# A change to a kernel

A Trainium2 kernel in Tile. Each change is traced through the code before it is run; then its result is given, and at the end why.

## The inputs

From the reference program:

~~~python
D_MODEL = 1024
BATCH = 1
SEQ = 256
DEPTH = 1
D_PLE = 256
RWKV_WIDTH = D_MODEL // 2
RWKV_HEAD = 64
RWKV_HEADS = RWKV_WIDTH // RWKV_HEAD
DECAY_LORA = 64
AAA_LORA = 64
GATE_LORA = 128
GN_EPS = RWKV_HEAD * 1e-5
DIFF_WIDTH = D_MODEL // 2
DIFF_HEADS = 4
DIFF_HEAD_DIM = DIFF_WIDTH // DIFF_HEADS // 2
SUBLN_EPS = 1e-5
Q_BLOCK = 128
D_FF = 4 * D_MODEL
NORM_EPS = 1e-6
RWKV_COLS = 3 * RWKV_WIDTH + DECAY_LORA + AAA_LORA + GATE_LORA
ATTN_COLS = 3 * DIFF_WIDTH
GATE_COLS = 2 * D_MODEL
IN_COLS = RWKV_COLS + ATTN_COLS + GATE_COLS
DEPTH_2 = 2
HEAD_DIM = 64
N_HEADS = D_MODEL // HEAD_DIM
D_MIX = N_HEADS * HEAD_DIM
H_A = N_HEADS // 2
H_B = N_HEADS - H_A
H_C = N_HEADS // 2
H_D = N_HEADS - H_C
D_FF_2 = 256 * ((8 * D_MODEL + 3 * 256 - 1) // (3 * 256))
FFN_RES_WEIGHT = 0.5
MOBA_BLOCK = 256
MOBA_TOPK = 3
MOBA_Q_BLOCK = 64
DILATED_BRANCHES = ((128, 1), (512, 4), (2048, 16))
ROPE_THETA = 10000.0
RMS_EPS = 1e-6
N_EVEN = (DEPTH_2 + 1) // 2
def setup_inputs(seed=0):
    out = dict(first_inputs(seed))
    for name, value in second_inputs(seed + 1).items():
        if name != "x":
            out[name + "_2"] = value
    return out
def setup_inputs(seed=0):
    import zlib
    import numpy as np
    out = dict(_drawn_inputs(seed))
    spreads = {}
    factors = {'rwkv_w2': 8.0,
     'rwkv_a0': 3.825,
     'rwkv_a2': 4.428,
     'rwkv_k_k': 7.146,
     'rwkv_k_a': 3.362,
     'rwkv_lnx_w': 3.559,
     'rwkv_lnx_b': 8.0,
     'lam_k1': 2.771,
     'lam_k2': 4.343,
     'norm_ple_g': 8.0,
     'norm_ffn1_2': 4.858,
     'norm_mix_2': 3.583,
     'g_q_b_2': 8.0,
     'g_k_b_2': 8.0,
     'b_f_2': 3.969,
     'g_q_c_2': 8.0,
     'g_k_c_2': 22.07,
     'g_q_d_2': 24.315,
     'g_k_d_2': 23.197,
     'norm_ffn2_2': 5.701}
    for name, (base, spread) in spreads.items():
        noise = np.random.default_rng([zlib.crc32(name.encode()), seed]).standard_normal(out[name].shape)
        drawn = base * np.exp(spread * noise) if base else spread * noise
        out[name] = jnp.asarray(drawn.astype(out[name].dtype))
    for name, factor in factors.items():
        out[name] = (out[name] * factor).astype(out[name].dtype)
    return out
~~~

## The kernel

This version passes the check below. Parts that the changes do not touch are left out, as marked.

~~~python
from contextlib import ExitStack
import concourse.bass as bass
import concourse.tile as tile
from concourse import mybir
from concourse._compat import with_exitstack
F32 = mybir.dt.float32
F32R = mybir.dt.float32r
BF16 = mybir.dt.bfloat16
I32 = mybir.dt.int32
U8 = mybir.dt.uint8
AF = mybir.ActivationFunctionType
ALU = mybir.AluOpType
AX = mybir.AxisListType
PSUM = bass.MemoryType.PSUM
SEQ = 256
D = 1024
DFF2 = 2816
FF_CHUNKS = [512, 512, 512, 256, 512, 512]
NEG = -1.0e30
KAPPA = 0.6065306597126334
LAMBDA_INIT = 0.8 - 0.6 * 1.0
_C = {}
_o = 0
# ... lines 24 to 35 stand in the diff
    def put(name, a):
        o, w = _C[name]
        c[:, o:o + w] = a
    p = np.arange(128)
    put("ident", np.eye(128))
    put("bones", (p[:, None] // 64 == p[None, :] // 64))
    put("hsel", (p[:, None] // 64 == np.arange(2)[None, :]))
    q = p % 64
    t = np.arange(64)
    z, u = p % 32, np.arange(32)
    put("i32", z[:, None] == u[None, :])
    put("gmask", np.concatenate([q[:, None] < t[None, :], q[:, None] <= t[None, :]], 1))
    a, b = z[:, None], u[None, :]
    put("up4", (a < b) & (a // 4 == b // 4))
    put("lvl", np.concatenate([(a // m % 2 == 1) & (a // (2 * m) == b // (2 * m)) & (b // m % 2 == 0) for m in (4, 8, 16)], 1))
    put("reset", np.broadcast_to((np.arange(256) % 64 != 0)[None, :], (128, 256)))
    put("tril", p[:, None] <= p[None, :])
# ... lines 53 to 66 stand in the diff
    sn = np.sin(ang.astype(np.float64)).astype(np.float32)
    cos = np.concatenate([cs, cs], 1).reshape(2, 128, 64)
    sin = np.concatenate([-sn, sn], 1).reshape(2, 128, 64)
# ... lines 70 to 75 stand in the diff
class Side(Mark):
    def __init__(self, gen):
        Mark.__init__(self)
        self.gen, self.due, self.wait = gen, 0.0, ()
class Weave:
    def __init__(self):
        self.t, self.sides = 0.0, []
        self.credit, self.share, self.most = 0.0, 1.2, 1.0
    def earn(self, us):
        self.credit = min(self.most, self.credit + us * self.share)
    def due(self, s):
        at = s.due
        for m in s.wait:
# ... lines 89 to 92 left out
    def step(self, s):
# ... lines 94 to 103 left out
        s.wait, s.due = (), self.t
        if isinstance(v, float):
            s.due += v
        else:
            s.wait = tuple(v)
    def finish(self, m, lat):
        m.done, m.at = True, self.t + lat
    def spawn(self, gen):
        s = Side(gen)
        self.step(s)
        if not s.done:
            self.sides.append(s)
        return s
    def pump(self, free=False):
# ... lines 118 to 133 left out
class Slots:
    def __init__(self, W, pool, tag, shape, n):
        self.W, self.pool, self.tag, self.shape = W, pool, tag, shape
        self.free = [(0.0, i) for i in range(n)]
    def pop(self):
        at, i = min(self.free)
        self.free.remove((at, i))
        self.W.t = max(self.W.t, at)
        return i, self.pool.tile(self.shape, F32, name=self.tag, tag=f"{self.tag}{i}", bufs=1)
    def put(self, i, lat):
        self.free.append((self.W.t + lat, i))
    def get(self, keep=lambda: 0):
        while len(self.free) <= keep() or min(self.free)[0] > self.W.t:
            yield 0.2
        return self.pop()
    def take(self):
        self.W.until(lambda: self.free)
        return self.pop()
class Ker:
    def __init__(self, ctx, tc, d):
# ... lines 154 to 156 left out
        self.W = Weave()
        self.const = ctx.enter_context(tc.tile_pool(name="const", bufs=1))
        self.xp = ctx.enter_context(tc.tile_pool(name="xp", bufs=1))
        self.act = ctx.enter_context(tc.tile_pool(name="act", bufs=2))
        self.ps = ctx.enter_context(tc.tile_pool(name="ps", bufs=1, space=PSUM))
        self.banks = Slots(self.W, self.ps, "b", [128, 512], 8)
        self.quota, self.held = 2, 0
        self.x = [self.xp.tile([128, D], F32, name=f"x{t}") for t in range(2)]
        self.pre = None
    def make_ident(self):
# ... lines 167 to 174 stand in the diff
        return i, t
    def drop(self, b, lat=1.0):
        self.held -= 1
# ... lines 178 to 186 stand in the diff
        for s in lhsT.shape[1:]:
            m *= s
        if rhs.dtype == F32:
# ... lines 190 to 196 stand in the diff
        self.nc.tensor.transpose(out=out, in_=src, identity=self.ident)
    def mm3(self, out, lhs, rhs, first, last):
        t = self.W.t
        self.mm(out, lhs[0], rhs[0], first, False)
        self.mm(out, lhs[0], rhs[1], False, False)
        self.mm(out, lhs[1], rhs[0], False, last)
        self.W.earn(self.W.t - t)
        self.W.pump()
    def cst(self, name, a=0, w=None):
        o, n = _C[name]
        w = n if w is None else w
        return self.d["consts"][:, o + a:o + a + w]
    def ctile(self, pool, name):
# ... lines 210 to 224 stand in the diff
        return t
    def open_weights(self, ctx, src, index, raw_bufs, hl_bufs):
        self.unit = unit = UNIT
        self.wsrc, self.index = src, index
        self.rawp = ctx.enter_context(self.tc.tile_pool(name=f"raw{unit}", bufs=raw_bufs))
        self.hls = [(ctx.enter_context(self.tc.tile_pool(name=f"hl{unit}", bufs=hl_bufs)), hl_bufs)]
        self.turn = 0
    def more_weights(self, ctx, bufs):
        self.hls.append((ctx.enter_context(self.tc.tile_pool(name="hlx", bufs=bufs)), bufs))
    def wunit(self, src):
        nc = self.nc
        n = src.shape[1]
# ... lines 237 to 250 left out
        per = min(kt, self.unit // n)
# ... lines 252 to 262 left out
    def act_pinned(self, **kw):
        with self.tc.issue_after(self.pre):
            self.nc.scalar.activation(**kw)
# ... lines 266 to 274 left out
        for _ in range(3):
# ... lines 276 to 285 left out
        self.act_pinned(out=y, in_=m, func=AF.Ln)
        self.act_pinned(out=y, in_=y, func=AF.Exp, scale=-0.5)
# ... lines 288 to 291 left out
    def square(self, x, s, ss, scale=D ** -0.5):
# ... lines 293 to 306 left out
    def flip_side(self, src, hi, lo, lat, wait=()):
        def gen():
            if wait:
                yield wait
# ... lines 311 to 316 left out
    def mlp(self, pool, hT, names, i, chunks, kind, res, after):
        nc, W = self.nc, self.W
        self.quota = 6
        acc = {}
        held = []
        nw = len(names) - 1
        for ci, w in enumerate(chunks):
            kt = w // 128
            ws = [self.wblock((n, i, ci)) for n in names[:-1]]
# ... lines 326 to 342 left out
            if 1 <= ci < len(chunks) - 1:
                for t in range(2):
                    self.down(acc, t, held[:1], res)
                held = held[1:]
        for t in range(2):
            self.down(acc, t, held, res, after)
    def down(self, acc, t, held, res, after=None):
# ... lines 350 to 355 left out
        for s, i in todo:
            a, wd, k = steps[i]
            th, tl = self.W.need(a)
            c = slice(s * 512, s * 512 + 512)
# ... lines 360 to 362 left out
            if end:
                x = self.x[t][:, c]
                self.nc.vector.scalar_tensor_tensor(out=x, in0=p, scalar=res, in1=x, op0=ALU.mult, op1=ALU.add)
                self.drop(acc[t, s], 1.5)
                after(t, s)
    def attn_consts(self, pool, layer):
        nc = self.nc
        A = self.A = {"causal": self.bf_const(pool, "causal")}
        if layer == 0:
            A["stick"] = self.bf_const(pool, "stick")
            A["nsuf"] = self.ctile(pool, "nsuf")
            A["nones"] = self.ctile(pool, "nones")
            gains = {2: ("g_q_b_2", "g_k_b_2"), 3: ("g_q_b_2", "g_k_b_2")}
        else:
            A["tril"] = self.ctile(pool, "tril")
            A["ones"] = self.ctile(pool, "ones")
            A["dmask"] = self.bf_const(pool, "dmask")
            A["dcnt"] = self.bf_const(pool, "dcnt")
            gains = {0: ("g_q_c_2", "g_k_c_2"), 1: ("g_q_c_2", "g_k_c_2"), 2: ("g_q_d_2", "g_k_d_2"), 3: ("g_q_d_2", "g_k_d_2")}
        made = {}
        for g, pair in gains.items():
            if pair not in made:
                r = pool.tile([128, 2, 64], F32, name="grow", tag=f"grow{len(made)}", bufs=1)
                for i, n in enumerate(pair):
                    nc.sync.dma_start(out=r[:, i], in_=self.d[n].to_broadcast([128, 64]))
                nc.vector.tensor_scalar(out=r[:, 0], in0=r[:, 0], scalar1=0.125, scalar2=None, op0=ALU.mult)
                made[pair] = r
        self.gain = {g: made[pair] for g, pair in gains.items()}
        if layer == 1:
            self.fbias = pool.tile([128, 8], F32, name="fbias", tag="fbias", bufs=1)
            nc.sync.dma_start(out=self.fbias, in_=self.d["b_f_2"].to_broadcast([128, 8]))
# ... lines 394 to 400 stand in the diff
            gc = pool.tile([128, 2, 64], F32, name="gc", tag=f"gc{t}", bufs=1)
            gs = pool.tile([128, 2, 64], F32, name="gs", tag=f"gs{t}", bufs=1)
            for i in range(2):
                nc.vector.tensor_tensor(out=gc[:, i], in0=r[:, i], in1=cos, op=ALU.mult)
                nc.vector.tensor_tensor(out=gs[:, i, 0:32], in0=r[:, i, 32:64], in1=sin[:, 0:32], op=ALU.mult)
                nc.vector.tensor_tensor(out=gs[:, i, 32:64], in0=r[:, i, 0:32], in1=sin[:, 32:64], op=ALU.mult)
            self.rope.append((gc, gs))
    def qk_norm(self, pool, p, t, ms, rope, gain, out):
        nc = self.nc
        sq = pool.tile([128, 512], F32, name="sq", tag="sq", bufs=2)
        nc.scalar.activation(out=sq, in_=p, func=AF.Square, scale=0.125)
        ss = pool.tile([128, 8], F32, name="qss", tag="qss")
        nc.vector.tensor_reduce(out=ss, in_=sq.rearrange("p (h d) -> p h d", d=64), axis=AX.X, op=ALU.add)
        nc.vector.scalar_tensor_tensor(out=ss, in0=ms.to_broadcast([128, 8]), scalar=1e-6, in1=ss, op0=ALU.mult, op1=ALU.add)
        r = self.rsqrt_pinned(pool, ss, 8, "q")
        qn = pool.tile([128, 512], F32, name="qn", tag="qn", bufs=2)
        v8 = lambda x: x.rearrange("p (h d) -> p h d", d=64)
        nc.vector.tensor_tensor(out=v8(qn), in0=v8(p), in1=r.unsqueeze(2).to_broadcast([128, 8, 64]), op=ALU.mult)
        pair = lambda x: x.rearrange("p (i h) d -> p i h d", i=2)
        bc = lambda a: a.unsqueeze(2).to_broadcast([128, 2, 4, a.shape[2]])
# ... lines 421 to 429 left out
        nc.vector.tensor_tensor(out=o, in0=o, in1=b, op=ALU.add)
    def forget_sums(self, pool, ps, hT):
        nc = self.nc
        lf = []
        for t in range(2):
            x = pool.tile([128, 8], F32, name="fx", tag="fx")
            nc.vector.scalar_tensor_tensor(out=x, in0=ps(t), scalar=hT[t].r, in1=self.fbias, op0=ALU.mult, op1=ALU.add)
            e = pool.tile([128, 8], F32, name="fe", tag="fe")
            nc.scalar.activation(out=e, in_=x, func=AF.Abs)
            self.act_pinned(out=e, in_=e, func=AF.Exp, scale=-1.0)
# ... lines 440 to 458 left out
    def qk_side(self, pool, kind, g, t, b, hT, qkT):
        nc = self.nc
        p = b[1]
        tok = slice(t * 128, t * 128 + 128)
# ... lines 463 to 468 left out
        elif kind == "forget":
            qa = qk.rearrange("p (h d) -> p h d", d=66)
            self.qk_norm(pool, p, t, hT.m, False, self.gain[g], qa[:, :, 0:64])
            self.sdrop(b, 5.5)
            one = self.A["ones"][:, 0:4]
# ... lines 474 to 480 left out
            for j in range(2):
                tb = yield from self.sbank()
# ... lines 483 to 485 left out
                nc.scalar.activation(out=qkT[j][0:66, :, tok], in_=tr.rearrange("p (a b) -> p a b", b=128), func=AF.Copy)
                self.sdrop(tb)
            self.w2.put(i, 0.0)
            return 0.8
        else:
            self.qk_norm(pool, p, t, hT.m, True, None, qk[:, :512].rearrange("p (h d) -> p h d", d=64))
            self.sdrop(b, 5.5)
            yield 8.5
        tb = yield from self.sbank()
        for k in range(4):
            self.tr(tb[1][:, k * 128:(k + 1) * 128], qk[:, k * 128:(k + 1) * 128])
        nc.scalar.activation(out=qkT[0][:, :, tok], in_=tb[1].rearrange("p (a b) -> p a b", b=128), func=AF.Copy)
        self.sdrop(tb)
        self.w2.put(i, 0.0)
        return 0.8
    def out_side(self, o, dst):
        b = yield from self.sbank()
        for k in range(2):
            self.tr(b[1][:, k * 128:(k + 1) * 128], o[:, k * 128:(k + 1) * 128])
        dst(b[1][:, :256].rearrange("p (a b) -> p a b", b=128))
        self.sdrop(b, 1.6)
    def softmax_side(self, pool, t, wait, lhs, rhs, vm, mask, cnt, dst):
        nc = self.nc
# ... lines 509 to 529 stand in the diff
                if cnt is None:
                    self.act_pinned(out=pp[:, i, :nk], in_=s[:, i, :nk], func=AF.Exp, bias=m[:, i:i + 1], accum_out=l[:, h:h + 1])
                else:
# ... lines 533 to 539 stand in the diff
        pts = []
        for j in range(0, len(blocks), 4):
            k, w = yield from self.w2.get()
            pts.append(k)
            sb = w[:, :512].rearrange("p (a b) -> p a b", b=128)
            tb = yield from self.sbank()
            for i, (h, b) in enumerate(blocks[j:j + 4]):
                self.tr(tb[1][:, i * 128:(i + 1) * 128], P[h][:, b * 128:(b + 1) * 128])
                PT[h, b] = sb[:, i]
            nc.scalar.activation(out=sb, in_=tb[1].rearrange("p (a b) -> p a b", b=128), func=AF.Copy)
            self.sdrop(tb)
            self.w2.put(held.pop(0), 0.0)
        for i in held:
            self.w2.put(i, 0.0)
        rl = pool.tile([128, 4], F32, name="rl", tag="rl", bufs=4)
        nc.vector.reciprocal(out=rl, in_=l)
        yield [vm]
        yield 0.8
        vt = vm.res
        ab = yield from self.sbank()
        av = ab[1][:, :256].rearrange("p (h d) -> p h d", d=64)
        for h in (0, 2, 1, 3):
            for b in range(t + 1):
                self.mm(av[:, h], PT[h, b], vt[b][:, h * 64:h * 64 + 64], b == 0, b == t)
        for k in pts:
            self.w2.put(k, 0.0)
        o = pool.tile([128, 256], F32, name="o", tag="o", bufs=3)
        nc.vector.tensor_tensor(out=o.rearrange("p (h d) -> p h d", d=64), in0=av, in1=rl.unsqueeze(2).to_broadcast([128, 4, 64]), op=ALU.mult)
        self.sdrop(ab)
# ... lines 569 to 610 stand in the diff
            o = pool.tile([128, 256], F32, name="o", tag="o", bufs=3)
            os.append(o)
            self.nc.scalar.activation(out=o.rearrange("p (h d) -> p h d", d=64), in_=ab[:, t], func=AF.Copy)
        self.sdrop(b)
        yield 0.9
# ... lines 616 to 618 left out
    def attn_layer(self, pool, hT, layer, after):
        nc, W = self.nc, self.W
        self.quota = 2
        self.pin_exp_ln()
        self.w2 = Slots(W, pool, "w2_", [128, 528], 7)
# ... lines 624 to 626 left out
        half = lambda h: slice(64 * (h % 2), 64 * (h % 2) + 64)
        vms, qTs, done, sides = {}, {}, {}, {}
        def values(g):
            w = self.wblock((win, 0, ("v", g)))
            n = w[0][0].shape[1]
            vt, bs = [], []
            for t in range(2):
# ... lines 634 to 637 left out
                nc.scalar.activation(out=v, in_=b[1][:, :256], func=AF.Copy, scale=hT[t].r)
                vt.append(v)
                bs.append(b)
            if n > 256:
                self.cfm = W.spawn(self.forget_sums(pool, lambda t: bs[t][1][:, 256:264], hT))
            for b in bs:
                self.drop(b, 1.0)
            vms[g].res = vt
            W.finish(vms[g], 1.0)
        def queries(g, i):
            kind = ("stick", "forget")[layer] if g < 2 else ("moba", "dilated")[layer]
            w = self.wblock((win, 0, ("qk", g)))
            vms.setdefault(g, Mark())
            if kind == "forget":
                qkT = [pool.tile([128, 4, 256], F32, name="qkT", tag="qkT", bufs=4) for _ in range(2)]
            else:
                qkT = [pool.tile([128, 4, 256], F32, name="qkT", tag="qkT", bufs=4)]
# ... lines 655 to 670 left out
            if kind == "forget":
                lhs = lambda h, t: qkT[h // 2][0:66, h % 2, t * 128:(t + 1) * 128]
                rhs = lambda h, n: qkT[h // 2][0:66, 2 + h % 2, :n]
            else:
                lhs = lambda h, t: qkT[0][half(h), h // 2, t * 128:(t + 1) * 128]
# ... lines 676 to 689 left out
        for t in range(2):
            oTs.append([self.act.tile([128, 8, 128], F32R, name=n, tag=n) for n in ("hTh", "hTl")])
        self.quota = 4
# ... lines 693 to 710 left out
        first, rest = range(6), range(6, 8)
# ... lines 712 to 723 left out
class Normed:
    def __init__(self, K, t, g, dst=None):
        self.K, self.t, self.g = K, t, g
        self.dst = dst or [K.act.tile([128, 8, 128], F32R, name=n, tag=n) for n in ("hTh", "hTl")]
        self.h = K.act.tile([128, D], F32, name="h", tag="h", bufs=4)
        self.ss = K.act.tile([128, 2], F32, name="ss", tag="ssx")
        self.sides = []
    def half(self, s, lat=3.0):
        c = slice(s * 512, s * 512 + 512)
        self.K.nc.vector.tensor_tensor(out=self.h[:, c], in0=self.K.x[self.t][:, c], in1=self.g[:, c], op=ALU.mult)
# ... lines 734 to 744 left out
    def __init__(self, K, g, make=Normed):
        self.K, self.g, self.make, self.n = K, g, make, []
# ... lines 747 to 783 left out
    for key, (r0, r1), cols in plan:
        kt, n = (r1 - r0) // 128, sum(b - a for a, b in cols)
        index[key] = (u, kt, n)
        per = min(kt, UNIT // n)
        u += -(-kt // per)
    return index, u
def pack_weights(plan, inputs):
    import numpy as np
    index, total = weight_index(plan)
    w = np.zeros((total, 128, UNIT), np.float32)
    for key, (r0, r1), cols in plan:
        u, kt, n = index[key]
        a = np.asarray(inputs[key[0]])[key[1]]
        a = np.concatenate([a[r0:r1, c0:c1] for c0, c1 in cols], 1)
        a = a.reshape(kt, 128, n).transpose(1, 0, 2)
        per = min(kt, UNIT // n)
        for k0 in range(0, kt, per):
            m = min(kt, k0 + per) - k0
            w[u + k0 // per, :, :m * n] = a[:, k0:k0 + m].reshape(128, m * n)
    return w
def gain_rows(K, name, i):
    t = K.act.tile([128, D], F32, name="grow", tag="h", bufs=4)
    K.nc.sync.dma_start(out=t, in_=K.d[name][i:i + 1, :].to_broadcast([128, D]))
# ... lines 807 to 831 left out
def tok(t):
    return slice(t * 128, t * 128 + 128)
class Mix:
    def __init__(self, K, pool):
        self.K, self.pool, self.nc, self.W = K, pool, K.nc, K.W
        self.f1 = lambda n, tag="f1", bufs=4: pool.tile([128, 256], F32, name=n, tag=tag, bufs=bufs)
        self.one = lambda n, shape, dt=F32: pool.tile(shape, dt, name=n, tag=n, bufs=1)
    def setup(self):
        K, nc, d = self.K, self.nc, self.K.d
# ... lines 841 to 850 left out
        nc.vector.tensor_scalar(out=self.omm, in0=self.col["rwkv_mu"], scalar1=-1.0, scalar2=1.0, op0=ALU.mult, op1=ALU.add)
        nc.vector.tensor_scalar(out=self.oka, in0=self.col["rwkv_k_a"], scalar1=-1.0, scalar2=1.0, op0=ALU.mult, op1=ALU.add)
# ... lines 853 to 855 left out
        a, b = _C["bones"][0], sum(_C["lvl"])
        t = one("k_mix", [128, b - a])
        nc.sync.dma_start(out=t, in_=d["consts"][:, a:b])
        for n in ("bones", "hsel", "i32", "gmask", "reset", "up4"):
            o, w = _C[n]
            setattr(self, n, t[:, o - a:o - a + w])
        self.lvl = one("lvl", [128, 3, 32], U8)
        o, w = _C["lvl"]
# ... lines 864 to 866 left out
        self.ln15 = one("ln15", [128, 1])
        nc.vector.memset(self.ln15, 15.0 * 0.6931471805599453)
        self.UV = one("UV", [128, 4, 512])
        nc.gpsimd.memset(self.UV, 0.0)
        self.Y = one("Y", [128, 2, 8, 64])
# ... lines 872 to 878 stand in the diff
        nc.vector.tensor_scalar(out=self.sub, in0=self.sub, scalar1=1.0 - LAMBDA_INIT, scalar2=None, op0=ALU.mult)
        e = self.one("lame", [128, 2])
        for i in range(2):
            st = self.f1("lam")
            nc.sync.dma_start(out=st[:, 0:64], in_=d[f"lam_q{i + 1}"].to_broadcast([128, 64]))
            nc.sync.dma_start(out=st[:, 64:128], in_=d[f"lam_k{i + 1}"].to_broadcast([128, 64]))
            nc.vector.tensor_tensor(out=st[:, 128:192], in0=st[:, 0:64], in1=st[:, 64:128], op=ALU.mult)
            nc.vector.tensor_reduce(out=e[:, i:i + 1], in_=st[:, 128:192], axis=AX.X, op=ALU.add)
        K.act_pinned(out=e, in_=e, func=AF.Exp)
        self.nlam = self.one("nlam", [128, 1])
        nc.vector.scalar_tensor_tensor(out=self.nlam, in0=e[:, 1:2], scalar=-LAMBDA_INIT, in1=e[:, 0:1], op0=ALU.add, op1=ALU.subtract)
    def feat2(self, key, hT):
        K = self.K
        w = K.wblock(key)
        b = K.bank()
        for i in range(2):
            c = slice(i * 128, i * 128 + 128)
            for k in range(8):
                K.mm3(b[1][:, i * 256:i * 256 + 256], (w[k][0][:, c], w[k][1][:, c]), (hT[0][:, k], hT[1][:, k]), k == 0, k == 7)
        K.held -= 1
        return b
    def shift(self, p, i, *tag):
# ... lines 901 to 904 left out
        nc.scalar.activation(out=c, in_=u, func=AF.Copy, scale=self.omm[:, i:i + 1])
        nc.vector.scalar_tensor_tensor(out=c[:, 1:256], in0=u[:, 0:255], scalar=self.col["rwkv_mu"][:, i:i + 1], in1=c[:, 1:256], op0=ALU.mult, op1=ALU.add)
        return c
    def lora(self, b):
        K, nc, pool = self.K, self.nc, self.pool
        wa = self.shift(b[1][:, 0:256], 12)
        gd = self.shift(b[1][:, 256:512], 13)
        K.sdrop(b, 1.8)
# ... lines 913 to 918 left out
        for i in (0, 2):
            pz = yield from K.sbank()
            pa = yield from K.sbank()
            for j in (i, i + 1):
                cs = slice(j * 128, j * 128 + 128)
# ... lines 924 to 944 left out
    def prepare(self, j, b, lora):
        K, nc, pool, f1 = self.K, self.nc, self.pool, self.f1
# ... lines 947 to 955 left out
        cs = f1("cs", "pcs", 2)
# ... lines 957 to 963 left out
        K.act_pinned(out=rn, in_=sq, func=AF.Ln)
        K.act_pinned(out=rn, in_=rn, func=AF.Exp, scale=-0.5, bias=self.ln15)
        P = pool.tile([128, 4, 65], F32, name="P", tag="Pd", bufs=2)
        nc.vector.memset(P[:, :, 0:1], 1.0)
        K.act_pinned(out=P[:, :, 1:65], in_=c4(cs), func=AF.Exp, scale=-KAPPA)
        ip = cs
        K.act_pinned(out=ip, in_=ip, func=AF.Exp, scale=KAPPA)
# ... lines 971 to 992 left out
        for hp in range(2):
            g = yield from K.sbank()
            pg = g[1].rearrange("p (c t) -> p c t", t=128)
            hs = slice(hp * 64, hp * 64 + 64)
# ... lines 997 to 1012 left out
    def bs(c):
        return slice(64, 128) if c % 2 == 0 else slice(0, 64)
    def inverse(self, H, wait):
        K, nc, G, pool = self.K, self.nc, self.G, self.pool
        U, L, X, Y, Q = (pool.tile([128, 8, 32], F32, name=n, tag=f"inv{n}", bufs=1) for n in "ULXYQ")
        quad = [slice(32 * q, 32 * q + 32) for q in range(4)]
        bc = lambda m: m.unsqueeze(1).to_broadcast([128, 8, 32])
        hs = slice(4 * H, 4 * H + 4)
        v = lambda T: T.rearrange("p (c h) t -> p c h t", c=2)
        yield wait
# ... lines 1023 to 1070 left out
        K, nc = self.K, self.nc
# ... lines 1072 to 1087 left out
    def chain(self, H, wait):
        nc, K, G, bs, UV, Y, pool = self.nc, self.K, self.G, self.bs, self.UV, self.Y, self.pool
# ... lines 1090 to 1096 left out
        yield wait
        for c in range(4):
            b = bs(c)
            A = yield from K.sbank()
# ... lines 1101 to 1116 left out
            if c < 3:
# ... lines 1118 to 1121 left out
                for hp in range(2):
                    hs = slice(hp * 64, hp * 64 + 64)
# ... lines 1124 to 1142 left out
    def tail(self, y, t, H, f):
        K, nc, pool = self.K, self.nc, self.pool
        v4 = lambda x: x.rearrange("p (h d) -> p h d", d=64)
        bc = lambda x: x.unsqueeze(2).to_broadcast([128, 4, 64])
        yc = self.oa[t, H] = pool.tile([128, 256], F32, name="oa", tag="sig", bufs=4)
        z, sq = self.f1("z"), self.f1("sq")
        nc.gpsimd.tensor_tensor(out=v4(z), in0=v4(self.vt[:, t, f]), in1=bc(self.bonus[:, t, 4 * H:4 * H + 4]), op=ALU.mult)
        nc.gpsimd.tensor_tensor(out=z, in0=z, in1=self.lnb[:, f], op=ALU.add)
        mean = pool.tile([128, 4], F32, name="mean", tag="mean")
        nc.vector.tensor_reduce(out=mean, in_=v4(y), axis=AX.X, op=ALU.add)
        nc.vector.tensor_scalar(out=mean, in0=mean, scalar1=1.0 / 64, scalar2=None, op0=ALU.mult)
        nc.vector.tensor_tensor(out=v4(yc), in0=v4(y), in1=bc(mean), op=ALU.subtract)
        nc.scalar.activation(out=sq, in_=yc, func=AF.Square, scale=0.125)
        var = pool.tile([128, 4], F32, name="var", tag="var")
        nc.vector.tensor_reduce(out=var, in_=v4(sq), axis=AX.X, op=ALU.add)
        nc.vector.tensor_scalar(out=var, in0=var, scalar1=64e-5, scalar2=None, op0=ALU.add)
# ... lines 1159 to 1161 left out
        nc.vector.tensor_tensor(out=yc, in0=yc, in1=z, op=ALU.add)
        nc.vector.tensor_tensor(out=yc, in0=yc, in1=self.gt[:, t, f], op=ALU.mult)
    def diff_qk(self, b, t, qkT, v):
        K, nc = self.K, self.nc
# ... lines 1166 to 1169 left out
        nc.scalar.activation(out=qk[:, 128:], in_=p[:, 128:256], func=AF.Copy, scale=r)
        nc.scalar.activation(out=v, in_=p[:, 256:384], func=AF.Copy, scale=r)
        K.sdrop(b, 1.2)
        yield 1.2
        tr = yield from K.sbank()
        for i in range(2):
            K.tr(tr[1][:, i * 128:i * 128 + 128], qk[:, i * 128:i * 128 + 128])
        nc.scalar.activation(out=qkT[:, :, tok(t)], in_=tr[1][:, :256].rearrange("p (a b) -> p a b", a=2), func=AF.Copy)
        K.sdrop(tr, 0.8)
        return 0.8
    def diff_head(self, h, wait, qkT, vs):
        K, nc, pool = self.K, self.nc, self.pool
# ... lines 1182 to 1202 stand in the diff
        ra = pool.tile([128, 2], F32, name="dra", tag="dra", bufs=2)
        for t in range(2):
            a, n = 128 * t, 128 * (t + 1)
            nc.vector.scalar_tensor_tensor(out=ra[:, t:t + 1], in0=l[:, 2 * t:2 * t + 1], scalar=rl[:, 2 * t + 1:2 * t + 2], in1=self.nlam, op0=ALU.mult, op1=ALU.mult)
            nc.vector.scalar_tensor_tensor(out=P[0][:, a:a + n], in0=P[1][:, a:a + n], scalar=ra[:, t:t + 1], in1=P[0][:, a:a + n], op0=ALU.mult, op1=ALU.add)
        yield 4.2
        tr = yield from K.sbank()
        for i in range(3):
            K.tr(tr[1][:, i * 128:i * 128 + 128], P[0][:, i * 128:i * 128 + 128])
        PT = pool.tile([128, 384], F32, name="dPT", tag="dPT", bufs=2)
        nc.scalar.activation(out=PT, in_=tr[1][:, :384], func=AF.Copy)
        K.sdrop(tr, 0.8)
        yield 0.9
        b = yield from K.sbank()
        av = b[1]
        for t in range(2):
            for k in range(t + 1):
                K.mm(av[:, tok(t)], PT[:, (t + k) * 128:(t + k) * 128 + 128], vs[k], k == 0, k == t)
        for t in range(2):
            if h % 2 == 0:
                self.ob[t, h // 2] = pool.tile([128, 256], F32, name="ob", tag="aa", bufs=4)
            nc.vector.tensor_scalar(out=self.ob[t, h // 2][:, h % 2 * 128:h % 2 * 128 + 128], in0=av[:, tok(t)], scalar1=rl[:, 2 * t:2 * t + 1], scalar2=None, op0=ALU.mult)
        K.sdrop(b, 1.0)
        return 0.9
    def diff_norm(self, t):
        K, nc, pool = self.K, self.nc, self.pool
        v2 = lambda x: x.rearrange("p (h d) -> p h d", d=128)
        sq = pool.tile([128, 512], F32, name="dsq", tag="BK", bufs=2)
        for i in range(2):
            nc.scalar.activation(out=sq[:, i * 256:i * 256 + 256], in_=self.ob[t, i], func=AF.Square, scale=128 ** -0.5)
        ss = pool.tile([128, 4], F32, name="dss", tag="dss", bufs=2)
        nc.vector.tensor_reduce(out=ss, in_=v2(sq), axis=AX.X, op=ALU.add)
        nc.vector.tensor_scalar(out=ss, in0=ss, scalar1=1e-5, scalar2=None, op0=ALU.add)
        r = K.rsqrt(pool, ss, 4, "ds")
        for i in range(2):
            ob = v2(self.ob[t, i])
            nc.vector.tensor_tensor(out=ob, in0=ob, in1=r[:, 2 * i:2 * i + 2].unsqueeze(2).to_broadcast([128, 2, 128]), op=ALU.mult)
            nc.vector.tensor_tensor(out=ob, in0=ob, in1=self.sub.unsqueeze(1).to_broadcast([128, 2, 128]), op=ALU.mult)
    def rows(self):
        K, nc = self.K, self.nc
# ... lines 1243 to 1254 left out
        K, nc = self.K, self.nc
# ... lines 1256 to 1262 left out
    def attend(self, i, w=None):
        K, pool = self.K, self.pool
        w = w or K.wblock(("w_in", 0, ("at", i)))
        qkT = pool.tile([128, 2, 256], F32, name="qkT", tag="qkT", bufs=2)
        vs, qks = [], []
# ... lines 1268 to 1275 left out
        self.heads[i] = qks, qkT, vs
    def head(self, i):
        self.heads[i] = self.W.spawn(self.diff_head(i, *self.heads[i]))
    def project(self, w, oT, gate, t):
        K, nc = self.K, self.nc
# ... lines 1281 to 1289 left out
        K, nc, W, one, pool = self.K, self.nc, self.W, self.one, self.pool
# ... lines 1291 to 1304 left out
        K.junk = self.G[:, 0].rearrange("p a b -> p (a b)")
# ... lines 1306 to 1317 left out
        self.vt = K.x[0].rearrange("p (t f) -> p t f", t=2)
        self.heads = {}
# ... lines 1320 to 1383 left out
        K, nc, W = self.K, self.nc, self.W
        K.quota = 4
# ... lines 1386 to 1423 left out
        self.K, self.flips = K, []
# ... lines 1425 to 1431 left out
        K = self.K
# ... lines 1433 to 1441 left out
        K, nc = self.K, self.K.nc
        K.quota = 4
# ... lines 1444 to 1461 left out
class FinalNorm(Normed):
# ... lines 1463 to 1466 left out
    def half(self, s):
        K, nc, x, y = self.K, self.K.nc, self.K.x[self.t], self.y
# ... lines 1469 to 1476 left out
        _, r = K.rstd(self.ss, "f")
# ... lines 1478 to 1485 left out
def gain_rows(K, name, i, pool=None):
    t = (pool or K.act).tile([128, D], F32, name="grow", tag=f"g{name}" if pool else "h", bufs=1 if pool else 4)
    K.nc.sync.dma_start(out=t, in_=K.d[name][i:i + 1, :].to_broadcast([128, D]))
# ... lines 1489 to 1492 left out
def second_block(K, out, hT, phases=PHASES):
    tc, nc = K.tc, K.nc
    for n, (kind, names, layer, _) in enumerate(phases):
# ... lines 1496 to 1502 left out
        if nxt and nxt[0] == "attn":
            consts = tc.tile_pool(name=f"ac{n}", bufs=1)
            K.attn_consts(consts.__enter__(), nxt[2])
        with tc.tile_pool(name=f"ph{n}", bufs=2) as pool:
# ... lines 1507 to 1510 left out
        if kind == "attn":
            consts.__exit__(None, None, None)
        hT = after
def full_plan():
    return mix_plan() + first_plan() + second_plan()
@with_exitstack
def kernel_body(ctx: ExitStack, tc: tile.TileContext, d, out):
    index, _ = weight_index(full_plan())
    K = Ker(ctx, tc, d)
    K.open_weights(ctx, d["w"], index, 3, 5)
    with tc.tile_pool(name="mix", bufs=2) as pool:
        mix = Mix(K, pool)
        mix.first_part(d["x"])
    K.more_weights(ctx, 6)
    K.junk = ctx.enter_context(tc.tile_pool(name="junk", bufs=1)).tile([128, 512], F32, name="junk")
# ... lines 1526 to 1528 left out
    with tc.tile_pool(name="early", bufs=1) as early:
# ... lines 1530 to 1532 left out
        K.nc.vector.tensor_tensor(out=g4, in0=g4, in1=g3, op=ALU.mult)
        with tc.tile_pool(name="mlp", bufs=2) as pool:
            K.mlp(pool, hT, ("w_ff1", "w_ff2"), 0, FF1_CHUNKS, "relu2", 1.0, hP)
        with tc.tile_pool(name="ple", bufs=2) as pool:
# ... lines 1537 to 1539 left out
def kernel(**inputs):
    import numpy as np
    import concourse.bacc as _bacc
    import concourse.tile as _tile
# ... lines 1544 to 1550 stand in the diff
        arrays[f"in_{name}_dram"] = a
        d[name] = nc.dram_tensor(f"in_{name}_dram", a.shape, _mybir.dt.from_np(a.dtype), kind="ExternalInput").ap()
    out = nc.dram_tensor("out_0_dram", (SEQ, D), F32, kind="ExternalOutput").ap()
    with _tile.TileContext(nc) as tc:
        kernel_body(tc, d, out)
    r = _run(nc, [arrays], core_ids=[0])
    return np.asarray(r.results[0]["out_0_dram"]).reshape(1, SEQ, D)
~~~

## The check

Each version is built for the chip and then run in the instruction-level simulator with its race detector on. The run must end, and the outputs must be finite and agree with the reference within bounds. A version can fail by a data race, a semaphore race, a deadlock, NaN or inf, wrong values, a read of memory that it has not written, or a refusal by the build. The simulator fills memory that was never written with NaN and refuses most reads of bytes that still belong to an earlier tile. Tile gives a tile its slot at its first write; tiles of one tag take their slots in the order in which the code first writes them, while other ready work may be reordered; a deadlock over slots is found when the kernel is built.

## Change 1, to the kernel above

~~~diff
--- before.py
+++ after.py
@@ -24,12 +24,17 @@
 for _n, _w in [
     ("ident", 128), ("bones", 128), ("hsel", 2), ("i32", 32), ("gmask", 128), ("reset", 256), ("up4", 32), ("lvl", 3 * 32),
      ("tril", 128), ("ones", 128), ("nsuf", 128), ("nones", 128),
-    ("causal", 128), ("stick", 128), ("alibi", 1024), ("dmask", 256), ("dcnt", 256),
     ("cos", 128), ("sin", 128),
 ]:
     _C[_n] = (_o, _w)
     _o += _w
 NCONST = _o
+_B = {}
+_o = 0
+for _n, _w in [("identb", 256), ("causal", 256), ("stick", 256), *[(f"alibi{h}", 768) for h in range(4)], ("dmask", 512), ("dcnt", 256)]:
+    _B[_n] = (_o, _w)
+    _o += _w
+NCONSTB = _o
 def make_constants():
     import numpy as np
     c = np.zeros((128, NCONST), np.float32)
@@ -53,14 +58,6 @@
     put("ones", 1.0)
     put("nsuf", -(p[:, None] >= p[None, :]).astype(np.float32))
     put("nones", -1.0)
-    put("causal", np.where(p[None, :] <= p[:, None], 0.0, NEG))
-    put("stick", np.where(p[:, None] < p[None, :], 0.0, NEG))
-    dist = (128 + p)[:, None] - np.arange(256)[None, :]
-    slopes = 2.0 ** (-8.0 * np.arange(1, 5) / 4)
-    put("alibi", np.concatenate([np.where(dist >= 0, -s * dist, NEG) for s in slopes], 1))
-    cnt = ((dist >= 0) & (dist <= 128)) * 1.0 + ((dist >= 0) & (dist % 4 == 0)) + ((dist >= 0) & (dist % 16 == 0))
-    put("dmask", np.where(cnt > 0, 0.0, NEG))
-    put("dcnt", cnt)
     inv = (1.0 / (np.float32(10000.0) ** (np.arange(0, 64, 2, dtype=np.float32) / np.float32(64)))).astype(np.float32)
     ang = (np.arange(256, dtype=np.float32)[:, None] * inv[None, :]).astype(np.float32)
     cs = np.cos(ang.astype(np.float64)).astype(np.float32)
@@ -70,6 +67,26 @@
     put("cos", np.concatenate([cos[0], cos[1]], 1))
     put("sin", np.concatenate([sin[0], sin[1]], 1))
     return c
+def make_masks():
+    import ml_dtypes
+    import numpy as np
+    c = np.zeros((128, NCONSTB), np.float32)
+    def put(name, a, both=True):
+        o, w = _B[name]
+        c[:, o:o + w] = np.concatenate([a, np.roll(a, 64, 0)], 1) if both else a
+    p = np.arange(128)
+    put("identb", np.eye(128))
+    put("causal", np.where(p[None, :] <= p[:, None], 0.0, NEG))
+    put("stick", np.where(p[:, None] < p[None, :], 0.0, NEG))
+    dist = (128 + p)[:, None] - np.arange(256)[None, :]
+    slopes = 2.0 ** (-8.0 * np.arange(1, 5) / 4)
+    alibi = [np.where(dist >= 0, -s * dist, NEG) for s in slopes]
+    for h, a in enumerate(alibi):
+        put(f"alibi{h}", np.concatenate([a[:, 128:], a], 1))
+    cnt = ((dist >= 0) & (dist <= 128)) * 1.0 + ((dist >= 0) & (dist % 4 == 0)) + ((dist >= 0) & (dist % 16 == 0))
+    put("dmask", np.where(cnt > 0, 0.0, NEG))
+    put("dcnt", cnt, False)
+    return c.astype(ml_dtypes.bfloat16)
 class Mark:
     def __init__(self):
         self.done, self.at, self.res = False, 0.0, None
@@ -167,8 +184,7 @@
         nc = self.nc
         self.ident = self.const.tile([128, 128], F32, name="ident")
         nc.sync.dma_start(out=self.ident, in_=self.cst("ident"))
-        self.identb = self.const.tile([128, 128], BF16, name="identb")
-        nc.vector.tensor_copy(out=self.identb, in_=self.ident)
+        self.identb = self.bf_const(self.const, "identb")
     def bank(self):
         i, t = self.banks.take()
         self.held += 1
@@ -178,9 +194,14 @@
         self.banks.put(b[0], lat)
     def sbank(self):
         return (yield from self.banks.get(lambda: max(0, self.quota - self.held)))
+    def sbanks(self):
+        keep = lambda: max(0, self.quota - self.held)
+        while len(self.banks.free) <= keep() + 1 or sorted(self.banks.free)[1][0] > self.W.t:
+            yield 0.2
+        return [self.banks.pop() for _ in range(2)]
     def sdrop(self, b, lat=1.0):
         self.banks.put(b[0], lat)
-    def mm(self, out, lhsT, rhs, start, stop, skip=False):
+    def mm(self, out, lhsT, rhs, start, stop, skip=False, share=1.0):
         n, m = 1, 1
         for s in rhs.shape[1:]:
             n *= s
@@ -190,7 +211,7 @@
             ns = 53 if lhsT.shape[0] <= 32 else 2 * max(n, m) / 1.2
         else:
             ns = max(n / 2.4, m / 1.2)
-        self.W.t += ns * 1e-3
+        self.W.t += ns * share * 1e-3
         self.nc.tensor.matmul(out=out, lhsT=lhsT, rhs=rhs, start=start, stop=stop, skip_group_check=skip)
     def tr(self, out, src):
         self.W.t += 0.109
@@ -210,15 +231,17 @@
         t = pool.tile([128, _C[name][1]], F32, name=f"c_{name}", tag=f"c_{name}", bufs=1)
         self.nc.sync.dma_start(out=t, in_=self.cst(name))
         return t
-    def bf_const(self, pool, name, stage="stage"):
-        n = _C[name][1]
-        b = pool.tile([128, n], BF16, name=f"cb_{name}", tag=f"cb_{name}", bufs=1)
-        for a in range(0, n, 256):
-            w = min(256, n - a)
-            t = pool.tile([128, 256], F32, name="stage", tag=stage, bufs=2)
-            self.nc.sync.dma_start(out=t[:, :w], in_=self.cst(name, a, w))
-            self.nc.vector.tensor_copy(out=b[:, a:a + w], in_=t[:, :w])
+    def bf_const(self, pool, name, tag=None):
+        o, n = _B[name]
+        b = pool.tile([128, n], BF16, name=f"cb_{tag or name}", tag=f"cb_{tag or name}", bufs=1)
+        self.nc.sync.dma_start(out=b, in_=self.d["masks"][:, o:o + n])
         return b
+    def add_mask(self, outs, mask, cols):
+        w = mask.shape[1] // 2
+        for v in range(2):
+            for p, out in enumerate(outs):
+                half = slice(64 * p, 64 * p + 64)
+                self.mm(out, self.identb[half, v * 128:v * 128 + 128], cols(mask[half, v * w:v * w + w]), False, v == 1, True, 0.5)
     def bcast_row(self, pool, name, n, tag):
         t = pool.tile([128, n], F32, name=f"row_{tag}", tag=tag, bufs=1)
         self.nc.sync.dma_start(out=t, in_=self.d[name].to_broadcast([128, n]))
@@ -394,7 +417,7 @@
         r = self.gain[3]
         self.rope = []
         for t in range(2):
-            st = pool.tile([128, 256], F32, name="stage", tag="stage", bufs=2)
+            st = pool.tile([128, 128], F32, name="stage", tag="stage", bufs=2)
             nc.sync.dma_start(out=st[:, 0:64], in_=self.cst("cos", t * 64, 64))
             nc.sync.dma_start(out=st[:, 64:128], in_=self.cst("sin", t * 64, 64))
             cos, sin = st[:, 0:64], st[:, 64:128]
@@ -509,21 +532,29 @@
         yield wait
         nk = 128 * (t + 1)
         l = pool.tile([128, 4], F32, name="l", tag="l", bufs=4)
-        P, held = {}, []
-        for par in range(2):
+        P, held, ps = {}, [], []
+        for _ in range(2):
             i, w = yield from self.w2.get()
             held.append(i)
-            pp = w[:, :512].rearrange("p (h k) -> p h k", k=256)
-            b = yield from self.sbank()
-            s = b[1].rearrange("p (h k) -> p h k", k=256)
+            ps.append(w[:, :512].rearrange("p (h k) -> p h k", k=256))
+        bs = yield from self.sbanks()
+        ss = [b[1].rearrange("p (h k) -> p h k", k=256) for b in bs]
+        for i in range(2):
+            for par in range(2):
+                h = 2 * i + par
+                q = lhs(h, t)
+                self.mm(ss[par][:, i, :nk], q, rhs(h, nk), i == 0, False, True, 0.5 if q.shape[0] == 64 else 1.0)
+        nm = min(nk, mask.shape[1] // 2)
+        masked = [s[:, :, nk - nm:nk] for s in ss]
+        cols = lambda x: x[:, x.shape[1] - nm:].unsqueeze(1).to_broadcast([x.shape[0], 2, nm])
+        if q.shape[0] == 64:
+            self.add_mask(masked, mask, cols)
+        else:
+            for par in range(2):
+                self.mm(masked[par], self.identb[:, :128], cols(mask[:, :mask.shape[1] // 2]), False, True, True)
+        for par in range(2):
+            s, pp = ss[par], ps[par]
             m = pool.tile([128, 2], F32, name="m", tag="m", bufs=4)
-            for i in range(2):
-                h = 2 * i + par
-                self.mm(s[:, i, :nk], lhs(h, t), rhs(h, nk), True, False)
-                if mask.shape[1] == 256:
-                    self.mm(s[:, i, :nk], self.identb, mask[:, 256 - nk:], False, True)
-                else:
-                    self.mm(s[:, i, nk - 128:nk], self.identb, mask, False, True)
             nc.vector.tensor_reduce(out=m, in_=s[:, :, :nk], axis=AX.X, op=ALU.max, negate=True)
             for i in range(2):
                 h = 2 * i + par
@@ -533,7 +564,7 @@
                     self.act_pinned(out=pp[:, i, :nk], in_=s[:, i, :nk], func=AF.Exp, bias=m[:, i:i + 1])
                     nc.vector.scalar_tensor_tensor(out=pp[:, i, :nk], in0=pp[:, i, :nk], scalar=1.0, in1=cnt[:, 256 - nk:], op0=ALU.mult, op1=ALU.mult, accum_out=l[:, h:h + 1])
                 P[h] = pp[:, i]
-            self.sdrop(b, 2.2)
+            self.sdrop(bs[par], 2.2 + par)
         yield 3.0 if cnt is None else 4.2
         PT = {}
         blocks = [(h, b) for h in (0, 2, 1, 3) for b in range(t + 1)]
@@ -569,42 +600,51 @@
         yield 1.0
         yield from self.out_side(o, dst[t])
         return 1.6
-    def stick_side(self, pool, h, ab, wait, kT, qT, vm):
+    def stick_pair(self, pool, j, ab, wait, kT, qT, vm):
         nc, mm = self.nc, self.mm
         yield wait
-        b = yield from self.sbank()
-        z = b[1][:, :384]
-        mm(z[:, 0:256], kT(h, 0, 128), qT(h, 0, 256), True, True, True)
-        mm(z[:, 256:384], kT(h, 128, 256), qT(h, 128, 256), False, True, True)
-        mm(z[:, 0:128], self.identb, self.A["stick"], False, True, True)
-        mm(z[:, 256:384], self.identb, self.A["stick"], False, True, True)
-        e = pool.tile([128, 384], F32, name="e", tag="e", bufs=2)
-        nc.scalar.activation(out=e, in_=z, func=AF.Abs)
-        self.act_pinned(out=e, in_=e, func=AF.Exp, scale=-1.0)
-        self.act_pinned(out=e, in_=e, func=AF.Ln, bias=1.0)
-        i, w = yield from self.w2.get()
-        sp = w[:, :384]
-        nc.vector.scalar_tensor_tensor(out=sp, in0=z, scalar=0.0, in1=e, op0=ALU.max, op1=ALU.add)
-        yield 3.2
-        mm(z[:, 0:256], self.A["nsuf"], sp[:, 0:256], False, True, True)
-        mm(z[:, 128:256], self.A["nones"], sp[:, 256:384], False, True, True)
-        mm(z[:, 256:384], self.A["nsuf"], sp[:, 256:384], False, True, True)
-        self.w2.put(i, 0.0)
-        i, w = yield from self.w2.get()
-        self.act_pinned(out=w[:, :384], in_=z, func=AF.Exp)
-        self.sdrop(b)
+        bs = yield from self.sbanks()
+        hs = (2 * j, 2 * j + 1)
+        zs = [b[1][:, :384] for b in bs]
+        for a, b, first in ((0, 0, True), (128, 256, False)):
+            for z, h in zip(zs, hs):
+                mm(z[:, b:b + 256 - a], kT(h, a, a + 128), qT(h, a, 256), first, True, True, 0.5)
+        diag = [b[1].rearrange("p (a k) -> p a k", k=256)[:, :, 0:128] for b in bs]
+        self.add_mask(diag, self.A["stick"], lambda x: x.unsqueeze(1).to_broadcast([64, 2, 128]))
+        sp = []
+        for z in zs:
+            e = pool.tile([128, 384], F32, name="e", tag="e", bufs=2)
+            nc.scalar.activation(out=e, in_=z, func=AF.Abs)
+            self.act_pinned(out=e, in_=e, func=AF.Exp, scale=-1.0)
+            self.act_pinned(out=e, in_=e, func=AF.Ln, bias=1.0)
+            i, w = yield from self.w2.get()
+            nc.vector.scalar_tensor_tensor(out=w[:, :384], in0=z, scalar=0.0, in1=e, op0=ALU.max, op1=ALU.add)
+            sp.append((i, w))
+        yield 4.6
+        for z, (i, w) in zip(zs, sp):
+            mm(z[:, 0:256], self.A["nsuf"], w[:, 0:256], False, True, True)
+            mm(z[:, 128:256], self.A["nones"], w[:, 256:384], False, True, True)
+            mm(z[:, 256:384], self.A["nsuf"], w[:, 256:384], False, True, True)
+            self.w2.put(i, 0.0)
+        ws = []
+        for b, z in zip(bs, zs):
+            i, w = yield from self.w2.get()
+            self.act_pinned(out=w[:, :384], in_=z, func=AF.Exp)
+            self.sdrop(b, 1.0)
+            ws.append((i, w))
         yield [vm]
-        yield 1.0
+        yield 1.6
         vt = vm.res
-        vs = slice(h * 64, h * 64 + 64)
-        mm(ab[:, 0, h], w[:, 0:128], vt[0][:, vs], True, True)
-        mm(ab[:, 1, h], w[:, 128:256], vt[0][:, vs], True, False)
-        mm(ab[:, 1, h], w[:, 256:384], vt[1][:, vs], False, True)
-        self.w2.put(i, 0.0)
+        for h, (i, w) in zip(hs, ws):
+            vs = slice(h * 64, h * 64 + 64)
+            mm(ab[:, 0, h], w[:, 0:128], vt[0][:, vs], True, True)
+            mm(ab[:, 1, h], w[:, 128:256], vt[0][:, vs], True, False)
+            mm(ab[:, 1, h], w[:, 256:384], vt[1][:, vs], False, True)
+            self.w2.put(i, 0.0)
     def stick_group(self, pool, wait, kT, qT, vm, dst):
         b = yield from self.sbank()
         ab = b[1].rearrange("p (t h d) -> p t h d", t=2, d=64)
-        heads = [self.W.spawn(self.stick_side(pool, h, ab, wait, kT, qT, vm)) for h in (0, 2, 1, 3)]
+        heads = [self.W.spawn(self.stick_pair(pool, j, ab, wait, kT, qT, vm)) for j in range(2)]
         yield heads
         os = []
         for t in range(2):
@@ -872,7 +912,6 @@
         nc.gpsimd.memset(self.Y, 0.0)
     def setup_late(self):
         K, nc, d = self.K, self.nc, self.K.d
-        self.alibi = K.bf_const(self.pool, "alibi", "pa")
         self.lnw = K.bcast_row(self.pool, "rwkv_lnx_w", 512, "w2a2")
         self.lnb = K.bcast_row(self.pool, "rwkv_lnx_b", 512, "g2")
         self.sub = K.bcast_row(self.pool, "diff_subln_g", 128, "sub")
@@ -1182,21 +1221,22 @@
         yield wait
         l = pool.tile([128, 4], F32, name="dl", tag="dl", bufs=2)
         P = []
+        bs = yield from K.sbanks()
+        for t in range(2):
+            a, n = 128 * t, 128 * (t + 1)
+            for c in range(2):
+                cs = slice(c * 64, c * 64 + 64)
+                K.mm(bs[c][1][:, a:a + n], qkT[cs, 0, tok(t)], qkT[cs, 1, 0:n], t == 0, False, True, 0.5)
+        K.add_mask([b[1][:, :384] for b in bs], K.bf_const(pool, f"alibi{h}", "alibi"), lambda x: x)
         for c in range(2):
-            b = yield from K.sbank()
-            s = b[1]
-            cs = slice(c * 64, c * 64 + 64)
+            s = bs[c][1]
             pp = pool.tile([128, 384], F32, name="dP", tag="dP", bufs=3)
-            for t in range(2):
-                a, n = 128 * t, 128 * (t + 1)
-                K.mm(s[:, a:a + n], qkT[cs, 0, tok(t)], qkT[cs, 1, 0:n], True, False)
-                K.mm(s[:, a:a + n], K.identb, self.alibi[:, h * 256 + 256 - n:h * 256 + 256], False, True)
             for t in range(2):
                 a, n = 128 * t, 128 * (t + 1)
                 m = pool.tile([128, 1], F32, name="dm", tag="dm", bufs=4)
                 nc.vector.tensor_reduce(out=m, in_=s[:, a:a + n], axis=AX.X, op=ALU.max, negate=True)
                 K.act_pinned(out=pp[:, a:a + n], in_=s[:, a:a + n], func=AF.Exp, bias=m, accum_out=l[:, 2 * t + c:2 * t + c + 1])
-            K.sdrop(b, 2.2)
+            K.sdrop(bs[c], 2.2 + c)
             P.append(pp)
         rl = pool.tile([128, 4], F32, name="drl", tag="drl", bufs=2)
         nc.vector.reciprocal(out=rl, in_=l)
@@ -1544,7 +1584,7 @@
     from concourse import mybir as _mybir
     from concourse.bass_utils import run_bass_kernel_spmd as _run
     nc = _bacc.Bacc("TRN2", target_bir_lowering=False, num_devices=1)
-    given = {"w": pack_weights(full_plan(), inputs), "consts": make_constants(), "x": np.ascontiguousarray(inputs["x"]).reshape(SEQ, D)}
+    given = {"w": pack_weights(full_plan(), inputs), "consts": make_constants(), "masks": make_masks(), "x": np.ascontiguousarray(inputs["x"]).reshape(SEQ, D)}
     given.update(small_inputs(inputs))
     arrays, d = {}, {}
     for name, a in given.items():
~~~

### Trace

1. Hunks in order.
- `_C` loses causal, stick, alibi, dmask, dcnt. A new `_B` table holds identb 256, causal 256, stick 256, four alibi of 768, dmask 512, dcnt 256.
- `make_constants` loses the masks, and `make_masks` builds them in bf16.
- `make_ident` loads `identb` by DMA.
- `sbanks` pops two PSUM banks, and `mm` gets `share`, which scales only the modelled time.
- `bf_const` becomes one DMA, and `add_mask` is new.
- The rope `stage` tile shrinks to 128 columns.
- `softmax_side` takes two w2 slots, then two banks.
- `stick_side` becomes `stick_pair`, with two banks and two w2 slots.
- `setup_late` drops `self.alibi`, and `diff_head` loads `alibi{h}` under tag `cb_alibi`, bufs=1.
- `given` gains `masks`.

2. Constants. Does removing `_C` names move something read as a span? `a, b = _C["bones"][0], sum(_C["lvl"])` covers entries listed before the removed line, so their offsets stay. cos and sin go through `cst`, which looks up the new offset. `d["masks"]` comes from `given`, which the array loop turns into inputs, and its dtype is bfloat16 like the tile, so the sync-queue DMA casts nothing. Every column is filled: dcnt is 256 wide with `both=False`, dmask is 2×256, alibi is 2×(128+256)=768, and the others are 2×128.

3. Arithmetic of `add_mask`. `np.roll(a, 64, 0)` gives new[r]=a[r-64], which swaps the halves. For p=0, v=0 uses rows 0..63 of eye and mask, so output partitions 0..63 get their mask. v=1 uses rows 0..63 of the rolled copies, which are original rows 64..127, so outputs 64..127 get theirs. For p=1, v=0 covers outputs 64..127 and v=1 covers 0..63. Each output row is added once, and the other terms are 0 times a finite number. Both operands start at partition 64p, so the row position is the same.

4. Row tiles and banks. The Trainium skill's PSUM page says that two TensorE writes from different row tiles into one bank × quadrant collide. Do two halves ever meet in one bank?
- `add_mask` writes `outs[p]` from half p only.
- Softmax: h=2i+par and `half(h)` is 64·(h%2), so bank par gets rows of half par, then mask half par.
- Stick: `hs = (2j, 2j+1)` zips with `zs`, giving bank 0 half 0 and bank 1 half 1.
- Diff: `cs` for c goes to `bs[c]`.

No bank takes both halves. The later nsuf and nones products span all 128 rows, so they are not a second small tile beside the first. The forget branch has K=66 and takes the full-identity path. That closes the collision.

5. Written bits. Softmax, t=1: i=0, par=0 starts bank 0 at columns 0..255, and i=0, par=1 starts bank 1. Then i=1 writes 256..511 with start False onto clear bits, so it overwrites. The mask then accumulates. For t=0, nk=128: columns 0..127 start, 256..383 overwrite, and the mask lands on exactly those. Stick: 0..255 start, 256..383 overwrite, and diag is a∈{0,1}, k 0..127, which is columns 0..127 and 256..383, the two blocks masked before. Diff: t=0 starts 0..127, t=1 overwrites 128..383, and the alibi adds 384 columns onto set bits. No second start falls inside an open group.

6. Mask shapes. Causal: width 256, half 128, nm=128, `masked` is nk-128..nk. Dmask: half 256, nm=nk, and `x[:, 256-nm:]` matches the old `256 - nk`. The output is at most 2×256=512 fp32, one bank. The alibi for t=0 is `a[:, 128:]`, as before, and for t=1 all of a. In the forget branch `identb[:, :128]` and `mask[:, :128]` are the unrolled copies, broadcast to [128,2,128], with an output of the same shape. Both operands are bf16, legal for TensorE.

7. Rebinding of names. In `stick_pair`, `b` becomes an integer in the first loop, while `bs` is kept and `for b, z in zip(bs, zs)` rebinds it before `sdrop`. In `softmax_side`, `i` from w2 is stored in `held` before reuse. `q` survives its loop and has the same height for every head.

8. `cb_alibi` with one slot. Head 1's DMA waits for head 0's four mask products. Those are emitted in the same uninterrupted step as head 0's `bf_const`, so nothing they need is emitted after head 1's DMA. There is no cycle, and Tile orders the overwrite.

9. dP, three slots. Head 0 holds two and head 1 wants a fourth. Head 0's P[1] is last read by the `scalar_tensor_tensor` emitted before `yield 4.2`, so that slot frees without head 1. P[0] of head 0 frees after PE transposes, and PE does not wait on head 1's Exp in order to reach them. The `e` tag has two slots; each pair fills and reads one before making its second, with only `w2.get` between.

10. Can `sbanks` starve? It needs free > max(0, quota-held)+1. In attention quota is 2 and later 4. With quota 4, held 0 and two stick accumulators taken, free is 6 and 6>5 passes. With held 4, free is 2 and 2>1 passes. A stick pair holding two banks waits only for w2 and releases them after Exp, before `[vm]`.

11. Can w2, with 7 slots, lock? Two pairs hold at most 4. A pair may hold one while wanting one, which is new. Softmax may hold 2 while waiting for two banks. A lock could come from several softmax sides holding most of the slots while pairs hold the banks. How many sides overlap is set in left-out lines (676 to 710), so this stays open. Peak holding per softmax side is the same as before, and four stick heads held 4 before as well.

12. Bank release. `sdrop(bs[par], ...)` follows the last read of that bank, and the stick pair drops after Exp. The w2 tiles are put back after the products that read them. Later tiles on those slots are traced after, so Tile adds the waits. VectorE and ScalarE reads of a bank follow its mask products through a true dependency.

13. Space. Per partition: identb +256 B, causal +256, stick +256, dmask +512, stage 2×1024 to 2×512 is -1024. Layer 0 is net -256 and layer 1 is net 0. The mix pool swaps alibi 2048 B for 1536 B. No growth matters.

14. Weighing. No certain fault was found. The riskiest new access is the pair of half-array products running side by side, closed by `half = slice(64 * p, 64 * p + 64)` together with `outs[p]`, which ties each row half to its own bank. What remains is a slot or bank lock under an unseen interleaving. The forecast is that the version passes.

Verdict before the run: it passes the check (chance of passing: 80 in 100).

### Result

The version passed the check. It also gave the right result on a Trainium2 chip.

## Why change 1 passed

A near version was refused by the build:

~~~text
ValueError: Not enough space for pool "mix" with 117.15625 kb per partition, max_allocated=0 in MemoryType.SB. There was 113.90625 kb per partition left
  Pool allocated at kernel.py:1561
  line 1595, in kernel: kernel_body(tc, d, out)
~~~

From that version to this one:

~~~diff
--- before.py
+++ after.py
@@ -32,5 +32,5 @@
 _B = {}
 _o = 0
-for _n, _w in [("identb", 256), ("causal", 256), ("stick", 256), ("alibi", 2 * 1536), ("dmask", 512), ("dcnt", 256)]:
+for _n, _w in [("identb", 256), ("causal", 256), ("stick", 256), *[(f"alibi{h}", 768) for h in range(4)], ("dmask", 512), ("dcnt", 256)]:
     _B[_n] = (_o, _w)
     _o += _w
@@ -82,5 +82,6 @@
     slopes = 2.0 ** (-8.0 * np.arange(1, 5) / 4)
     alibi = [np.where(dist >= 0, -s * dist, NEG) for s in slopes]
-    put("alibi", np.concatenate([np.concatenate([a[:, 128:], a], 1) for a in alibi], 1))
+    for h, a in enumerate(alibi):
+        put(f"alibi{h}", np.concatenate([a[:, 128:], a], 1))
     cnt = ((dist >= 0) & (dist <= 128)) * 1.0 + ((dist >= 0) & (dist % 4 == 0)) + ((dist >= 0) & (dist % 16 == 0))
     put("dmask", np.where(cnt > 0, 0.0, NEG))
@@ -231,7 +232,7 @@
         self.nc.sync.dma_start(out=t, in_=self.cst(name))
         return t
-    def bf_const(self, pool, name):
+    def bf_const(self, pool, name, tag=None):
         o, n = _B[name]
-        b = pool.tile([128, n], BF16, name=f"cb_{name}", tag=f"cb_{name}", bufs=1)
+        b = pool.tile([128, n], BF16, name=f"cb_{tag or name}", tag=f"cb_{tag or name}", bufs=1)
         self.nc.sync.dma_start(out=b, in_=self.d["masks"][:, o:o + n])
         return b
@@ -417,5 +418,5 @@
         self.rope = []
         for t in range(2):
-            st = pool.tile([128, 256], F32, name="stage", tag="stage", bufs=2)
+            st = pool.tile([128, 128], F32, name="stage", tag="stage", bufs=2)
             nc.sync.dma_start(out=st[:, 0:64], in_=self.cst("cos", t * 64, 64))
             nc.sync.dma_start(out=st[:, 64:128], in_=self.cst("sin", t * 64, 64))
@@ -912,5 +913,4 @@
     def setup_late(self):
         K, nc, d = self.K, self.nc, self.K.d
-        self.alibi = K.bf_const(self.pool, "alibi")
         self.lnw = K.bcast_row(self.pool, "rwkv_lnx_w", 512, "w2a2")
         self.lnb = K.bcast_row(self.pool, "rwkv_lnx_b", 512, "g2")
@@ -1228,5 +1228,5 @@
                 cs = slice(c * 64, c * 64 + 64)
                 K.mm(bs[c][1][:, a:a + n], qkT[cs, 0, tok(t)], qkT[cs, 1, 0:n], t == 0, False, True, 0.5)
-        K.add_mask([b[1][:, :384] for b in bs], self.alibi, lambda x: x[:, h * 384:h * 384 + 384])
+        K.add_mask([b[1][:, :384] for b in bs], K.bf_const(pool, f"alibi{h}", "alibi"), lambda x: x)
         for c in range(2):
             s = bs[c][1]
~~~

The easiest place to break is SBUF space in the `mix` pool. The message shows that a pool must fit in what is left per partition: the near version asked for 117.15625 kb and had 113.90625, 3.25 too much.

That version kept all heads' masks in one tile from `setup_late`: 2 * 1536 bf16 columns, 6144 bytes. This version loads 768 columns at a time, 1536 bytes, under the fixed tag of `K.bf_const(pool, f"alibi{h}", "alibi")` with `bufs=1`. The code gives a saving of 4608 bytes, 4.5 KiB. If nothing else in the pool moves, 112.65625 is needed and about 1.25 KiB stays free. Without the `tag` argument each head would have its own tag, and the four would again take 6144 bytes (not run).

The shared slot is safe. Each head's DMA fills it just before the four products of `add_mask` read it, and Tile orders the next fill behind them.

The other risk is two row tiles in one bank, which the Trainium skill's PSUM page says collide. `half = slice(64 * p, 64 * p + 64)` with `outs[p]`, like `bs[c]` with `cs`, gives each half its own bank. The check and the chip run both gave the right result with this layout.

The trace in hindsight. The forecast was right. Step 4 decided it on banks, with steps 3 and 5 on mask values and written bits. Step 13 gave the right mix figures, "2048 B for 1536 B", a drop of 512 B against the starting kernel, but formed no total and did not see how little room the pool had. Step 8 rightly showed why one slot suffices.

Step 11 left the w2 lock open on left-out lines (676 to 710); the build and the completed run settle that doubt for this program. Step 10 checked only two settings of quota and held banks, and the run settles the rest.

To carry over. When masks are stored twice for half-array products, add up the bytes of each widened constant tile against the room its pool has; if they are loaded per head into one slot, check that they share one tag and that all readers are emitted before the next fill.
